# A change to a kernel

A Trainium2 kernel in Tile for eight cores. Each change is traced through the code before it is run; then its result is given, and at the end why.

## The inputs

From the reference program:

~~~python
D_MODEL = 1024
BATCH = 1
SEQ = 512
DEPTH = 1
CHUNK = 64
QUERY_BLOCK = 128
HEAD_DIM = 64
SB_HEADS = 8
RW_HEADS = 8
BRANCH_WIDTH = 512
N_BRANCHES = 2
DECAY_LORA = 64
ICLR_LORA = 64
GATE_LORA = 160
D_FF = 2816
CONV_WIDTH = 3
NORM_EPS = 1e-6
GN_EPS = 64e-5
SB_COLS = 3 * BRANCH_WIDTH
RW_COLS = 3 * BRANCH_WIDTH + DECAY_LORA + ICLR_LORA + GATE_LORA
GATE_COLS = N_BRANCHES * D_MODEL
IN_COLS = SB_COLS + RW_COLS + GATE_COLS
kernel_name = "stickbreak_rwkv7_gated_hybrid"
_drawn_inputs = setup_float32
def setup_float32(seed: int = 0) -> dict:
    key = jax.random.key(0)
    ks = jax.random.split(key, 26)
    L = DEPTH
    def nrm(k, shape, scale):
        return scale * jax.random.normal(k, shape, jnp.float32)
    def gain(k, shape):
        return 1.0 + 0.02 * jax.random.normal(k, shape, jnp.float32)
    return {
        "x": jax.random.normal(ks[0], (BATCH, SEQ, D_MODEL), jnp.float32),
        "attn_norm_g": gain(ks[1], (L, D_MODEL)),
        "w_in": nrm(ks[2], (L, D_MODEL, IN_COLS), D_MODEL ** -0.5),
        "q_norm_g": gain(ks[3], (L, HEAD_DIM)),
        "k_norm_g": gain(ks[4], (L, HEAD_DIM)),
        "rwkv_shift_mu": jax.random.uniform(ks[5], (L, RW_COLS), jnp.float32),
        "decay_base": jax.random.uniform(ks[6], (L, BRANCH_WIDTH), jnp.float32, minval=-6.0, maxval=1.0),
        "decay_up": nrm(ks[7], (L, DECAY_LORA, BRANCH_WIDTH), 0.5 * DECAY_LORA ** -0.5),
        "iclr_base": jax.random.uniform(ks[8], (L, BRANCH_WIDTH), jnp.float32, minval=-1.0, maxval=1.0),
        "iclr_up": nrm(ks[9], (L, ICLR_LORA, BRANCH_WIDTH), 0.5 * ICLR_LORA ** -0.5),
        "out_gate_up": nrm(ks[10], (L, GATE_LORA, BRANCH_WIDTH), GATE_LORA ** -0.5),
        "key_k": 0.85 + 0.02 * jax.random.normal(ks[11], (L, BRANCH_WIDTH), jnp.float32),
        "key_a": gain(ks[12], (L, BRANCH_WIDTH)),
        "bonus_rk": nrm(ks[13], (L, RW_HEADS, HEAD_DIM), 0.1),
        "group_norm_w": gain(ks[14], (L, BRANCH_WIDTH)),
        "group_norm_b": nrm(ks[15], (L, BRANCH_WIDTH), 0.02),
        "branch_gate_b": nrm(ks[16], (L, N_BRANCHES, D_MODEL), 0.02),
        "w_branch": nrm(ks[17], (L, N_BRANCHES, BRANCH_WIDTH, D_MODEL), BRANCH_WIDTH ** -0.5),
        "w_out": nrm(ks[18], (L, D_MODEL, D_MODEL), D_MODEL ** -0.5),
        "ffn_norm_g": gain(ks[19], (L, D_MODEL)),
        "w_ffn_up": nrm(ks[20], (L, D_MODEL, 2 * D_FF), D_MODEL ** -0.5),
        "ffn_conv_w": nrm(ks[21], (L, CONV_WIDTH, 2 * D_FF), CONV_WIDTH ** -0.5),
        "ffn_conv_b": nrm(ks[22], (L, 2 * D_FF), 0.02),
        "w_ffn_down": nrm(ks[23], (L, D_FF, D_MODEL), D_FF ** -0.5),
    }
def setup_float32(seed=0):
    import zlib
    import numpy as np
    out = dict(_drawn_inputs(seed))
    spreads = {}
    factors = {'attn_norm_g': 3.549,
     'q_norm_g': 200.0,
     'k_norm_g': 200.0,
     'decay_up': 7.688,
     'key_k': 200.0,
     'key_a': 8.0,
     'group_norm_w': 185.15,
     'group_norm_b': 191.933,
     'branch_gate_b': 8.0,
     'ffn_norm_g': 21.847,
     'ffn_conv_b': 22.493}
    for name, (base, spread) in spreads.items():
        noise = np.random.default_rng([zlib.crc32(name.encode()), seed]).standard_normal(out[name].shape)
        drawn = base * np.exp(spread * noise) if base else spread * noise
        out[name] = __import__('jax').numpy.asarray(drawn.astype(out[name].dtype))
    for name, factor in factors.items():
        out[name] = (out[name] * factor).astype(out[name].dtype)
    return out
def setup_inputs():
    return {k: jnp.asarray(v).astype(jnp.bfloat16) for k, v in setup_float32(0).items()}
~~~

## The kernel

This version passes the check below. Parts that the changes do not touch are left out, as marked.

~~~python
from contextlib import ExitStack
import numpy as np
import ml_dtypes
import concourse.bass as bass
import concourse.tile as tile
from concourse import mybir
GROUPS = [list(range(8))]
AF = mybir.ActivationFunctionType
ALU = mybir.AluOpType
BF = mybir.dt.bfloat16
F32 = mybir.dt.float32
NORM_EPS = 1e-6
# ... lines 13 to 15 left out
WARM0 = 7
WARM0B = 9
WARM1 = 4
# ... lines 19 to 28 stand in the diff
    return {
        "x": (None, c, None),
        "decay_base": (None, c),
# ... lines 32 to 76 left out
def kernel(tc, ins, outs):
    nc = tc.nc
    V, A, G, T = nc.vector, nc.scalar, nc.gpsimd, nc.tensor
    mm = T.matmul
# ... lines 81 to 85 left out
    with ExitStack() as es:
        P = es.enter_context(tc.sbuf_pool(name="sb", bufs=1))
        WK = es.enter_context(tc.sbuf_pool(name="wk", bufs=2))
# ... lines 89 to 91 left out
        es.enter_context(tc.manual_schedule(engines={mybir.EngineType.Activation, mybir.EngineType.SP, mybir.EngineType.PE, mybir.EngineType.DVE, mybir.EngineType.Pool}))
        def ps(name):
            return PR.tile([128, 512], F32, name=name, tag="bank")
        def pl(name):
            return PR.tile([128, 512], F32, name=name, tag="long", bufs=1)
        def pb(name):
            return PB.tile([128, 512], F32, name=name, tag="bank")
        def copy2(i, out, in_):
            if i == 0:
                V.tensor_copy(out=out, in_=in_)
            else:
                A.copy(out, in_)
# ... lines 104 to 110 left out
        def C(n):
            o, w = coff[n]
            return ct[:, o:o + w] if o < NC1 else ct2[:, o - NC1:o - NC1 + w]
        ident = C("ident")
# ... lines 115 to 123 left out
        rows = ("decay_base", "iclr_base", "key_k", "key_a", "bonus_rk", "group_norm_w", "group_norm_b")
# ... lines 125 to 129 left out
        H = P.tile([128, 8, 8, 64], BF, name="H", tag="H")
        es1 = ExitStack()
        cc1 = es1.enter_context(tc.collective(replica_groups=GROUPS, shared_outs=[H[:]], sems=2))
# ... lines 133 to 149 left out
        SET6, SET2, SET24, SET0 = "natural_log_exp_and_others", "sigmoid_and_others", "softplus", "exp_and_others"
# ... lines 151 to 166 left out
        V.tensor_copy(out=cG[:], in_=pg8[:].bitcast(BF)[:, 0:8])
# ... lines 168 to 172 left out
        def gather(cc, dst, src, make):
            for i in range(2):
                ks = slice(4 * i, 4 * i + 4)
                make(ks)
                inc = cc.remote_dma_broadcast_einops(dst[:, :, ks, :].rearrange("p r k t -> p r (k t)"), src[:, ks, :].rearrange("p k t -> p (k t)"), remote_sem=cc.sems[i], repeat="R p f -> S p R f")
                cc.wait_inc(cc.sems[i], inc, acquire=[dst[:, :, ks, :]])
# ... lines 179 to 200 left out
        V.tensor_copy(out=cB[:], in_=pc[:].bitcast(BF)[:, 0:4])
        omB = P.tile([128, 3], F32, name="omB")
        V.tensor_scalar(omB[:], cB[:, 0:3], -1.0, 1.0, ALU.mult, ALU.add)
        qkg = P.tile([128, 1], F32, name="qkg")
        V.tensor_copy(out=qkg[:], in_=cB[:, 3:4])
# ... lines 206 to 210 left out
        w_g = P.tile([128, 8, 128], BF, name="w_g")
        nc.sync.dma_start(out=w_g[:], in_=wi[:, :, 3200:3328])
        w_vg = P.tile([128, 8, 96], BF, name="w_vg")
        nc.sync.dma_start(out=w_vg[:, :, 0:64], in_=wi[:, :, bass.ds(pid * 64 + 1024, 64)])
        nc.sync.dma_start(out=w_vg[:, :, 64:96], in_=wi[:, :, 3328:3360])
        w_pg = P.tile([128, 2, 8, 128], BF, name="w_pg")
# ... lines 217 to 235 left out
        w_o = P.tile([128, 8, 1024], BF, name="w_o", tag="w_o")
# ... lines 237 to 253 left out
        def two(ap, n):
            return ap.unsqueeze(1).to_broadcast([128, 2, n])
        def v256(p):
            return p[:].rearrange("p (j c) -> p j c", j=2)
        def v128(p, o=0):
            return p[:, o:o + 256].rearrange("p (j c) -> p j c", j=2)
        cA = P.tile([128, 10], F32, name="cA")
        MU_R, MU_K, MU_V, DB, IB, KK, KA, BRK, GW, GB = [cA[:, i:i + 1] for i in range(10)]
# ... lines 262 to 264 left out
        for h in range(2):
            mm(pca[64 * h:64 * h + 64, 0:10], ra[:], ident[0:10, 0:10], start=True, stop=True)
# ... lines 267 to 272 stand in the diff
        B2 = lambda v: v.rearrange("p (j c) -> p j c", j=2)
        def r_wa():
            pwa = [ps("pwa0"), ps("pwa1")]
            a = WK.tile([128, 513], F32, name="shf", tag="shf")
            G.memset(a[:, 0:1], 0.0)
            r.xwa = P.tile([128, 512], BF, name="xwa")
            for kh in range(2):
                for h in range(2):
                    for k in range(4 * kh, 4 * kh + 4):
                        mm(pwa[h][:, 0:256], w_wa[:, k, :], H[:, 4 * h:4 * h + 4, k, :], start=k == 0, stop=k == 7)
            for h in range(2):
                c = slice(256 * h, 256 * h + 256)
                A.activation(a[:, 256 * h + 1:256 * h + 257], pwa[h][:, 0:256], AF.Copy, scale=cB[:, 0:1])
                V.scalar_tensor_tensor(r.xwa[:, c], pwa[h][:, 0:256], omB[:, 0:1], a[:, c], ALU.mult, ALU.add)
# ... lines 287 to 289 left out
        def r_k():
# ... lines 291 to 300 left out
        def r_ksh():
# ... lines 302 to 307 left out
        def r_u():
# ... lines 309 to 325 left out
        def r_r():
            r.pr = ps("prr")
            proj_packed(r.pr, w_rw[:, 0])
        def r_n():
            pn = ps("pn")
            mm(pn[:, 0:256], C("bd"), r.ksq[:], start=True, stop=True)
            r.rn = P.tile([128, 256], F32, name="rn", tag="rn")
            V.tensor_scalar(r.rn[:], pn[:, 0:256], 1e-24, None, ALU.max)
        def r_v():
            r.pv = pb("prv")
            proj_packed(r.pv, w_rw[:, 2])
        def r_E():
# ... lines 338 to 340 left out
            E2 = P.tile([128, 256], F32, name="E2")
# ... lines 342 to 349 left out
            r.AR = P.tile([128, 2, 256], BF, name="AR")
            r.Bt = P.tile([128, 2, 128], BF, name="Bt")
            r.Kt = P.tile([128, 2, 128], BF, name="Kt")
            r.Bh = P.tile([128, 2, 128], BF, name="Bh")
            r.Kh = P.tile([128, 2, 128], BF, name="Kh")
            bb = P.tile([128, 256], F32, name="bb", tag="bb")
            V.scalar_tensor_tensor(bb[:], kk[:], -1.0, r.ic[:], ALU.mult, ALU.mult)
            V.tensor_tensor(r.AR[:, :, 0:128], j2(kk), j2(E3), ALU.mult)
            V.tensor_tensor(r.Bt[:], j2(bb), j2(E1), ALU.mult)
            fk = P.tile([128, 256], F32, name="fk", tag="fk")
            G.tensor_scalar(fk[:], r.ic[:], KA, omKA[:], ALU.mult, ALU.add)
            r.k2 = P.tile([128, 256], F32, name="k2")
            G.tensor_tensor(r.k2[:], r.xk[:], fk[:], ALU.mult)
            shift_v(r.pr, 0, r.a, r.xr[:])
            r.E1, r.E2 = E1, E2
        def r_E2():
            V.tensor_tensor(r.AR[:, :, 128:256], j2(r.xr), j2(r.E2), ALU.mult)
            V.tensor_tensor(r.Kt[:], j2(r.k2), j2(r.E1), ALU.mult)
        def r_X():
# ... lines 369 to 379 stand in the diff
            r.Dg = P.tile([64, 8, 64], BF, name="Dg")
            G.tensor_tensor(r.Dg[:], ident[0:64, 0:64].unsqueeze(1).to_broadcast([64, 8, 64]), e4s[:].unsqueeze(2).to_broadcast([64, 8, 64]), ALU.mult)
            r.rk = P.tile([128, 256], BF, name="rk")
            G.tensor_tensor(r.rk[:], r.xr[:], r.k2[:], ALU.mult)
        r.NB, r.NK, r.GT, r.INT, r.N8 = [[None] * 2 for _ in range(5)]
        r.pb = [None] * 2
        r.NT = [None] * 2
        def r_A1():
            pa = [pl("pa0"), ps("pa1")]
            for j in range(2):
                for h in range(2):
                    hs = slice(64 * h, 64 * h + 64)
                    mm(pa[h][:, 128 * j:128 * j + 128], r.AR[hs, j, 0:128], r.Bt[hs, j, :], start=True, stop=True)
            for j in range(2):
                for h in range(2):
                    hs = slice(64 * h, 64 * h + 64)
                    mm(pa[h][:, 256 + 128 * j:384 + 128 * j], r.Bt[hs, j, :], r.AR[hs, j, 0:128], start=True, stop=True)
            msk = C("sl8su8").rearrange("p (u c) -> p u c", u=2).unsqueeze(2).to_broadcast([128, 2, 2, 128])
            for h in range(2):
                n8 = P.tile([128, 2, 2, 128], BF, name="n8%d" % h, tag="n8%d" % h)
                V.tensor_tensor(n8[:], pa[h][:].rearrange("p (u j c) -> p u j c", u=2, j=2), msk, ALU.mult)
                it = P.tile([128, 2, 128], BF, name="it%d" % h)
# ... lines 402 to 434 stand in the diff
            v = v256(p)
            n8 = r.N8[h]
# ... lines 437 to 440 left out
            V.tensor_tensor(t[:].rearrange("p j (u c) -> p (j u) c", u=2), p[:].rearrange("p (a c) -> p a c", c=128), ident.unsqueeze(1).to_broadcast([128, 4, 128]), ALU.add)
            r.IS[h] = t
        def r_q(h):
# ... lines 444 to 446 left out
            for j in range(2):
                mm(v[:, j, 128:256], t[:, j, 128:256], t[:, j, 0:128], start=True, stop=False)
                mm(v[:, j, 128:256], C("nident2"), t[:, j, 0:128], start=False, stop=True)
# ... lines 450 to 455 left out
        def r_x8(h):
# ... lines 457 to 465 left out
        def r_tok():
            pat = ps("pat")
            patb = pat[:].bitcast(BF)[:, 0:256].rearrange("p (j c) -> p j c", j=2)
            for j in range(2):
                T.transpose(patb[:, j, :], r.AR[:, j, 0:128], ident)
            pp = ps("ptv")
            v = v128(pp)
            for j in range(2):
                mm(v[:, j, :], j2(r.xv)[:, j, :], C("cent"), start=True, stop=True)
            r.Vt = P.tile([128, 2, 128], BF, name="Vt")
            A.copy(r.Vt[:], v)
            r.Rt = [P.tile([128, 2, 128], BF, name="Rt%d" % h) for h in range(2)]
            for h in range(2):
                A.copy(r.Rt[h][:, :, 0:64], patb[:, :, 64 * h:64 * h + 64])
        def r_z(m, h):
            p = ps("z%d" % h)
            v = v128(p)
# ... lines 483 to 489 stand in the diff
            p = ps("xn%d" % h)
            v = v256(p)
            x = r.X[h]
            for j in range(2):
                if not last:
                    mm(v[:, j, 0:128], C("ident2"), x[:, j, 0:128], start=True, stop=False)
                    mm(v[:, j, 0:128], x[:, j, 128:256], r.Z[h][:, j, :], start=False, stop=True)
                mm(v[:, j, 128:256], C("ident2"), x[:, j, 128:256], start=True, stop=False)
                mm(v[:, j, 128:256], r.Z[h][:, j, :], x[:, j, 128:256], start=False, stop=True)
            y = P.tile([128, 2, 256], BF, name="x%d_%d" % (m, h))
# ... lines 500 to 507 stand in the diff
            for h in range(2):
                v = B2(pp[:, 128 * h:128 * h + 128])
                for j in range(2):
                    mm(v[:, j, :], r.NK[h][:, j, 0:128], r.Vt[:, j, 64 * h:64 * h + 64], start=True, stop=True)
            for h in range(2):
                A.copy(r.Rt[h][:, :, 64:128], B2(pp[:, 128 * h:128 * h + 128]))
        def r_tk():
            pp = ps("ptm")
            tk = P.tile([128, 2, 2, 128], BF, name="tk")
            v = pp[:].bitcast(BF)[:, 0:512].rearrange("p (a j c) -> p a j c", a=2, j=2)
            for a, src in ((0, r.Bh), (1, r.Kh)):
                for j in range(2):
                    T.transpose(v[:, a, j, :], src[:, j, :], ident)
# ... lines 521 to 523 left out
        def r_qq(h):
# ... lines 525 to 531 left out
        def r_ee(h):
            p = ps("ee%d" % h)
            v = v128(p)
            for j in range(2):
                mm(v[:, j, :], ident, r.Rt[h][:, j, :], start=True, stop=False)
                mm(v[:, j, :], r.GT[h][:, j, :], r.Q[h][:, j, :], start=False, stop=True)
# ... lines 538 to 540 left out
        def r_wp(h):
            p = ps("wp%d" % h)
            v = v128(p)
            for j in range(2):
                mm(v[:, j, :], ident, r.Q[h][:, j, :], start=True, stop=False)
                mm(v[:, j, :], r.X[h][:, j, 128:256], r.Er[h][:, j, :], start=False, stop=True)
            w = P.tile([128, 2, 128], BF, name="wp%d" % h)
# ... lines 548 to 554 stand in the diff
                h, j = i // 2, i % 2
                for c in range(2):
                    cs = slice(64 * c, 64 * c + 64)
                    o = 256 + 64 * i
                    mm(r.pm[c][0:64, o:o + 64], r.Kk[cs, j, 64 * h:64 * h + 64], r.Vt[cs, j, 64 * h:64 * h + 64], start=i == 0, stop=True, skip_group_check=True)
        def r_mg():
            for i in range(4):
                h, j = i // 2, i % 2
                for c in range(2):
                    cs = slice(64 * c, 64 * c + 64)
                    p = r.pm[c]
                    mm(p[0:64, 64 * i:64 * i + 64], r.WP[h][cs, j, 0:64], r.Bk[cs, j, 64 * h:64 * h + 64], start=False, stop=True, skip_group_check=True)
            for i in range(4):
                h, j = i // 2, i % 2
                for c in range(2):
                    cs = slice(64 * c, 64 * c + 64)
# ... lines 571 to 583 stand in the diff
                hs = slice(64 * h, 64 * h + 64)
                for j in range(2):
                    mm(r.py[hs, 128 * j:128 * j + 128], r.Vt[:, j, hs], r.NK[h][:, j, 128:256], start=j == 0, stop=True, skip_group_check=True)
        def r_qt():
            pq = ps("pqt")
            for h in range(2):
                for j in range(2):
# ... lines 591 to 637 stand in the diff
            yn = P.tile([128, 256], F32, name="yn", tag="kk")
            V.tensor_tensor(rg[:], rg[:], s.gwg[:], ALU.mult)
            V.tensor_tensor(yn[:], r.py[:, 0:256], rg[:], ALU.mult)
            r.orw = P.tile([128, 512], BF, name="orw")
            for h in range(2):
                hs = slice(64 * h, 64 * h + 64)
                V.tensor_tensor(r.orw[64:128, 256 * h:256 * h + 256], yn[hs, :], r.t2[hs, :], ALU.add)
        def up_branch(n):
            ns = slice(64 * n, 64 * n + 64)
            for oc in range(8):
                for k in range(8):
                    mm(r.ups[n][:, oc, :], w_br[ns, k, 128 * oc:128 * oc + 128], OB[ns, k, :], start=oc == 0 and k == 0, stop=True, skip_group_check=True)
        def r_up():
# ... lines 651 to 655 left out
        def r_prs():
            V.tensor_tensor(r.prs[:], r.ups[0], GA[0][:], ALU.mult)
        def r_eg():
            p = r.pg1
            eg = P.tile([128, 512], F32, name="eg", tag="ug")
            V.tensor_scalar(eg[:], p[:], s.cC[:, 9:10], -80.0, ALU.add, ALU.max)
            A.activation(eg[:], eg[:], AF.Exp, scale=-1.0)
            A.activation(eg[:], eg[:], AF.Ln, bias=1.0)
            A.activation(s.gsd[1][:], eg[:].rearrange("p (r t) -> p r t", r=8), AF.Exp, scale=-1.0)
# ... lines 665 to 670 stand in the diff
        def s_qkA():
            s.qks = P.tile([128, 512], BF, name="qks", tag="qks")
# ... lines 673 to 681 stand in the diff
        def s_qT():
            s.qT = P.tile([64, 512], BF, name="qT")
            G.tensor_tensor(s.qT[:], s.qk0[0:64, :], s.qr[0:64, :], ALU.mult)
        def s_kT():
            s.kT = P.tile([64, 512], BF, name="kT")
# ... lines 687 to 713 stand in the diff
            for st in range(4):
# ... lines 715 to 759 stand in the diff
                mm(po[0:64, 128 * b:512], s.vS[:, b, :], s.wT[b], start=b == 0, stop=b == 3)
            s.osb = P.tile([64, 512], BF, name="osb", tag="vTs")
            V.tensor_copy(out=s.osb[:], in_=po[0:64, :])
        def s_cc():
            pcc = ps("pcc")
            T.transpose(pcc[:].bitcast(BF)[:, 0:34], rc[:], ident[0:34, 0:34])
# ... lines 766 to 770 left out
            s.gsd = [P.tile([128, 8, 64], BF, name="gsd%d" % n, tag="gsd%d" % n) for n in range(2)]
            r.prs = P.tile([128, 8, 64], BF, name="prs")
# ... lines 773 to 783 stand in the diff
            A.preload_act_table_set(SET0)
            t0 = P.tile([128, 512], BF, name="t0")
            A.activation(t0[:], s.xg0[:], AF.Tanh, scale=0.5)
            t1g = P.tile([128, 512], BF, name="t1g")
            A.activation(t1g[64:96, :], s.xg1[64:96, :], AF.Tanh, scale=0.5)
            gate_out(0, s.ug)
            s.sg0 = P.tile([128, 512], BF, name="sg0")
            s.sg1 = P.tile([128, 512], BF, name="sg1")
# ... lines 792 to 806 stand in the diff
            send(0, OB[0:64], s.osb[:].rearrange("p (r t) -> p r t", r=8), "R p S t -> S p R t")
        def send(i, dst, src, pat):
            inc = r.cc.remote_dma_broadcast_einops(dst, src, remote_sem=r.cc.sems[i], rearrange=pat)
            r.cc.wait_inc(r.cc.sems[i], inc, acquire=[dst])
        es3 = ExitStack()
        def x_R():
            send(1, OB[64:128], r.orw[64:128, :].rearrange("p (r t) -> p r t", r=8), "R p S t -> S p R t")
        def x_G(n):
# ... lines 815 to 821 stand in the diff
        cC = s.cC
        pr = P.tile([128, 8, 64], BF, name="pr", tag="gsd")
# ... lines 824 to 828 left out
        for g in range(2):
            gs = slice(4 * g, 4 * g + 4)
            V.tensor_tensor(pr[:, gs], r.ups[1][:, gs], GA[1][:, gs], ALU.mult)
            V.tensor_tensor(mx[:, gs], pr[:, gs], r.prs[:, gs], ALU.add)
            for i in range(2):
                for oc in range(4 * i, 4 * i + 4):
                    for k in range(4 * g, 4 * g + 4):
                        mm(p2[i][:, 64 * (oc % 4):64 * (oc % 4) + 64], w_o[:, k, 128 * oc:128 * oc + 128], mx[:, k, :], start=oc % 4 == 0 and k == 0, stop=True, skip_group_check=True)
# ... lines 837 to 840 left out
        pm = ps("pm")
# ... lines 842 to 851 left out
        with tc.collective(replica_groups=GROUPS, shared_outs=[H2[:]], sems=2) as cc2:
            gather(cc2, H2, h2, lambda ks: V.tensor_tensor(h2[:, ks], x2g[:, ks], r2[:].unsqueeze(1).to_broadcast([128, 4, 64]), ALU.mult))
        x2b = P.tile([128, 8, 64], BF, name="x2b", tag="is0")
        A.copy(x2b[:], x2[:])
        pxt = ps("pxt")
        pxv = pxt[:].bitcast(BF)
        for k in range(8):
            T.transpose(pxv[0:64, 128 * k:128 * k + 128], x2b[:, k, :], ident)
        x2t = P.tile([64, 1024], BF, name="x2t", tag="xg1")
        V.tensor_copy(out=x2t[:], in_=pxv[0:64, :])
# ... lines 862 to 865 left out
        PF = es.enter_context(tc.psum_pool(name="pf", bufs=6))
        PD = es.enter_context(tc.psum_pool(name="pd", bufs=2))
# ... lines 868 to 883 stand in the diff
            up(0, i, hf, range(4))
        def ffn(hh, i):
# ... lines 886 to 888 left out
            for hf in range(2):
# ... lines 890 to 892 left out
                u = WK.tile([128, 256], F32, name="u%d" % hf, tag="u%d" % hf)
                A.activation(u[0:n, :], p[0:n, c:c + 256], AF.Identity, scale=cC[0:n, c0 + 4:c0 + 5], bias=cC[0:n, 28 + 2 * i + hf:29 + 2 * i + hf])
                for d in (1, 2):
                    lo = d if hh == 0 else 0
                    V.scalar_tensor_tensor(u[0:n, lo:256], p[0:n, c + lo - d:c + 256 - d], cC[0:n, c0 + 4 - 2 * d:c0 + 5 - 2 * d], u[0:n, lo:256], ALU.mult, ALU.add)
# ... lines 898 to 901 left out
        def down(q, fq=None):
# ... lines 903 to 911 left out
            for o in order:
# ... lines 913 to 916 left out
                if o[1] == 2:
                    copy2(o[0], part[:, q, 512 * o[0]:512 * o[0] + 512], ps[o[0]][:])
            inc = 0
            for o in range(2):
                os = slice(64 * o, 64 * o + 64)
                inc += cc.remote_dma_broadcast_einops(ex[os, q], part[os, q], remote_sem=cc.sems[q], rearrange="R (S p) (f n) -> S (p f) R n", sizes={"S": 8, "f": 8})
            cc.wait_inc(cc.sems[q], inc, acquire=[ex[:, q]])
        def finish(q):
            p = (PD if q in (1, 2) else PF).tile([128, 512], F32, name="pd", tag="d" if q in (1, 2) else "f")
            for r in range(8):
                mm(p[:, 0:128], ident, ex[:, q, r, :], start=r == 0, stop=r == 7)
# ... lines 928 to 934 stand in the diff
                t0 = 128 * q + 64 * o
                nc.sync.dma_start(out=outs[0][0, t0:t0 + 64, :].rearrange("(r t) (f n) -> (t f) r n", r=8, f=4), in_=fins[q][32 * o:32 * o + 32])
# ... lines 937 to 948 left out
~~~

## The check

Each version is built for the chip and then run in the instruction-level simulator with its race detector on. The run must end, and the outputs must be finite and agree with the reference within bounds. A version can fail by a data race, a semaphore race, a deadlock, NaN or inf, wrong values, a read of memory that it has not written, or a refusal by the build. The simulator fills memory that was never written with NaN and refuses most reads of bytes that still belong to an earlier tile. Tile gives a tile its slot at its first write; tiles of one tag take their slots in the order in which the code first writes them, while other ready work may be reordered; a deadlock over slots is found when the kernel is built. The race detector takes semaphore waits and drains, with what follows from them, as order. Queue order serves between TensorE's matmuls and transposes, except in the row-tile case below; on another engine it does not order a compute instruction's write after an earlier compute instruction's read, whatever the distance. It also counts as data races, when nothing orders them, two engines on one PSUM bank and 32-partition quadrant, reads included; two matmuls from different row tiles of one tiling mode into one bank and quadrant; and two Pool instructions in which different Q7 cores both read or both write the same 16 partitions, the cores being counted from each operand's start partition. A wait on an engine's compute instruction covers its earlier compute instructions. Most reads of SBUF or PSUM bytes last written under another tensor's name are refused, padding included.

## Change 1, to the kernel above

~~~diff
--- before.py
+++ after.py
@@ -19,10 +19,11 @@
 WARM2 = 2
 WARM3 = 1
 ORDER = """
-r_wa r_k r_ksh r_u r_r r_n r_v s_qkP r_E s_qkA r_A1 s_pg0:0
-r_s:0 r_s:1 s_pg0:1 s_nrm r_nb r_q:0 r_q:1 r_X s_vg:0 s_qT s_kT r_x8:0 r_x8:1 s_vg:1 r_E2 r_tok r_z:16:0 r_z:16:1 s_g:0 r_A2 r_x:16:0 r_x:16:1 s_g:1 r_nk r_z:32:0 r_z:32:1 s_vS s_zz r_G
-r_av r_x:32:0 r_x:32:1 s_sp s_cc r_tk r_qq:0 r_qq:1 s_t0 r_kv r_ee:0 r_ee:1 s_C:0 r_wp:0 r_wp:1 s_C:1 r_mg r_y1 r_qt
-r_ch:0 r_ch:1 s_C:2 r_ch:2 s_C:3 r_ch:3 s_C:4 r_ch:4 s_C:5 r_ch:5 s_C:6 s_e s_gate r_ch:6 r_bo s_av x_O x_G:0 r_fin r_up x_R r_eg r_prs x_G:1
+r_wa r_k r_ksh r_u r_r r_n r_v s_qkP r_E s_qkA r_A1 s_g:0 s_g:1 r_s:0 r_s:1 s_g:2 r_nt:0 r_nt:1 r_q:0 s_nrmP r_q:1 s_g:3
+r_x8:0 r_x8:1 r_z:16:0 r_z:16:1 r_E2 r_X s_vg:0 s_nrmA s_vg:1 r_x:16:0 r_x:16:1 s_gA r_G1 s_qT s_kT s_vg:2 r_z:32:0 r_z:32:1 r_nk:0 s_vg:3
+r_x:32:0 r_x:32:1 r_tok r_nk:1 s_vgA s_pg0:0 s_cc r_av r_A2:0 r_A2:1 r_tk s_pg0:1 r_qq:0 r_qq:1 s_pg0:2 s_vS r_ee:0 r_ee:1 s_pg0:3 r_G2 s_t0 r_wp:0 r_wp:1 s_zz:0 s_zz:1 r_kv
+s_ld24 r_mg s_zz:2 s_zz:3 r_y1 r_qt s_sp r_ch:0 r_ch:1 r_bo r_ch:2 s_gate r_ch:3 s_C:0 s_C:1 r_ch:4 s_C:2 r_ch:5 s_C:3 r_ch:6 s_C:4 s_C:7 s_eB r_fin1 s_C:5 s_C:6 s_C:8 s_C:9 s_eA r_fin2
+s_av x_O x_G:0 r_pg1 r_up x_R r_eg r_prs x_G:1
 """
 def input_shard_spec():
     c = ("core_a", "core_b", "hbm")
@@ -267,6 +268,8 @@
         V.tensor_copy(out=cA[:], in_=pca[:, 0:10])
         V.tensor_scalar(omA[:], cA[:, 0:3], -1.0, 1.0, ALU.mult, ALU.add)
         V.tensor_scalar(omKA[:], KA, -1.0, 1.0, ALU.mult, ALU.add)
+        brkm = P.tile([128, 128], BF, name="brkm")
+        G.tensor_scalar(brkm[:], C("bd"), BRK, None, ALU.mult)
         class NS:
             pass
         r, s = NS(), NS()
@@ -369,11 +372,13 @@
             a = shift_a(r.pv, 2)
             r.xv = P.tile([128, 256], BF, name="xv")
             shift_v(r.pv, 2, a, r.xv[:])
-        def r_G():
+        def r_G1():
             E4 = r.E2[:].rearrange("p (c t) -> p c t", t=64)[:, :, 63:64]
             e4b = E4.to_broadcast([128, 4, 64])
             G.tensor_tensor(c4(r.Bh), c4(r.Bt), e4b, ALU.mult)
             G.tensor_tensor(c4(r.Kh), c4(r.Kt), e4b, ALU.mult)
+        def r_G2():
+            E4 = r.E2[:].rearrange("p (c t) -> p c t", t=64)[:, :, 63:64]
             e4s = P.tile([64, 8], F32, name="e4s")
             for h in range(2):
                 G.tensor_copy(out=e4s[:, 4 * h:4 * h + 4], in_=E4[64 * h:64 * h + 64, :, 0])
@@ -402,33 +407,28 @@
                 G.tensor_tensor(it[:], n8[:, 1], two(ident, 128), ALU.add)
                 r.INT[h], r.N8[h] = it, n8
             r.pb = pa
-        def r_nb():
-            for h in (1, 0):
-                nt = P.tile([128, 2, 128], BF, name="nt%d" % h)
-                V.tensor_tensor(nt[:], v128(r.pb[h], 256), two(C("su64iu64")[:, 0:128], 128), ALU.mult)
-                gt = P.tile([128, 2, 128], BF, name="gt%d" % h)
-                G.tensor_tensor(gt[:], nt[:], two(ident, 128), ALU.subtract)
-                r.GT[h] = gt
-        def r_A2():
-            p = [ps("pb%d" % h) for h in range(2)]
-            for j in range(2):
-                for h in range(2):
-                    hs = slice(64 * h, 64 * h + 64)
-                    mm(p[h][:, 128 * j:128 * j + 128], r.Bt[hs, j, :], r.AR[hs, j, 128:256], start=True, stop=True)
-            for h in range(2):
-                nb = P.tile([128, 2, 128], BF, name="nb%d" % h)
-                V.tensor_tensor(nb[:], v128(p[h]), two(C("su64iu64")[:, 128:256], 128), ALU.mult)
-                r.NB[h] = nb
-        def r_nk():
-            p = [ps("pkm%d" % h) for h in range(2)]
-            for j in range(2):
-                for h in range(2):
-                    hs = slice(64 * h, 64 * h + 64)
-                    mm(p[h][:, 256 * j:256 * j + 256], r.Kt[hs, j, :], r.AR[hs, j, :], start=True, stop=True)
-            for h in range(2):
-                nk = P.tile([128, 2, 256], BF, name="nk%d" % h)
-                V.tensor_tensor(nk[:], B2(p[h][:]), two(C("su64iu64"), 256), ALU.mult)
-                r.NK[h] = nk
+        def r_nt(h):
+            nt = P.tile([128, 2, 128], BF, name="nt%d" % h)
+            V.tensor_tensor(nt[:], v128(r.pb[h], 256), two(C("su64iu64")[:, 0:128], 128), ALU.mult)
+            gt = P.tile([128, 2, 128], BF, name="gt%d" % h)
+            G.tensor_tensor(gt[:], nt[:], two(ident, 128), ALU.subtract)
+            r.GT[h] = gt
+        def r_A2(h):
+            p = ps("pb%d" % h)
+            hs = slice(64 * h, 64 * h + 64)
+            for j in range(2):
+                mm(p[:, 128 * j:128 * j + 128], r.Bt[hs, j, :], r.AR[hs, j, 128:256], start=True, stop=True)
+            nb = P.tile([128, 2, 128], BF, name="nb%d" % h)
+            V.tensor_tensor(nb[:], v128(p), two(C("su64iu64")[:, 128:256], 128), ALU.mult)
+            r.NB[h] = nb
+        def r_nk(h):
+            p = ps("pkm%d" % h)
+            hs = slice(64 * h, 64 * h + 64)
+            for j in range(2):
+                mm(p[:, 256 * j:256 * j + 256], r.Kt[hs, j, :], r.AR[hs, j, :], start=True, stop=True)
+            nk = P.tile([128, 2, 256], BF, name="nk%d" % h)
+            V.tensor_tensor(nk[:], B2(p[:]), two(C("su64iu64"), 256), ALU.mult)
+            r.NK[h] = nk
         r.IS, r.X4T, r.IQ, r.X, r.Z = [[None] * 2 for _ in range(5)]
         def r_s(h):
             p = ps("s%d" % h)
@@ -483,7 +483,7 @@
             for j in range(2):
                 mm(v[:, j, :], r.GT[h][:, j, :], r.X[h][:, j, 0:128], start=True, stop=True)
             z = P.tile([128, 2, 128], BF, name="z%d_%d" % (m, h))
-            V.tensor_copy(out=z[:], in_=v)
+            copy2(h, z[:], v)
             r.Z[h] = z
         def r_x(m, h):
             last = m == 32
@@ -500,8 +500,7 @@
             if last:
                 V.tensor_tensor(y[:, :, 128:256], v[:, :, 128:256], two(C("m%d" % m)[:, 128:256], 128), ALU.mult)
             else:
-                for u in (slice(0, 128), slice(128, 256)):
-                    V.tensor_tensor(y[:, :, u], v[:, :, u], two(C("m%d" % m)[:, u], 128), ALU.mult)
+                V.tensor_tensor(y[:], v, two(C("m%d" % m), 256), ALU.mult)
             r.X[h] = y
         def r_av():
             pp = ps("pav")
@@ -548,7 +547,18 @@
             V.tensor_copy(out=w[:], in_=v)
             r.WP[h] = w
         r.pm = [None] * 2
-        r.MT, r.GG = [None] * 2, [None] * 2
+        r.MT = [P.tile([128, 4, 128], BF, name="mt%d" % c) for c in range(2)]
+        r.GG = [P.tile([128, 4, 64], F32, name="gg%d" % c) for c in range(2)]
+        r.St = [None] + [P.tile([128, 128], BF, name="st%d" % c) for c in range(1, 8)]
+        r.QT = P.tile([128, 512], BF, name="QT")
+        def pads():
+            for c in range(2):
+                G.memset(r.MT[c][:], 0.0)
+                G.memset(r.GG[c][64:128], 0.0)
+            G.memset(r.QT[64:128, :], 0.0)
+            for t in r.St[1:]:
+                G.memset(t[:], 0.0)
+        pads()
         def r_kv():
             r.pm = [ps("mg0"), ps("mg1")]
             for i in range(4):
@@ -571,13 +581,11 @@
                     p = r.pm[c]
                     o = 256 + 64 * i
                     mm(p[0:64, o:o + 64], r.Bk[cs, j, 64 * h:64 * h + 64], r.WP[h][cs, j, 64:128], start=False, stop=True, skip_group_check=True)
-            for c in range(2):
+            V.tensor_copy(out=r.St[1][0:64, 0:64], in_=r.pm[0][0:64, 256:320])
+            for c in (1, 0):
                 p = r.pm[c]
-                mt = P.tile([64, 4, 64], BF, name="mt%d" % c)
-                gg = P.tile([64, 4, 64], F32, name="gg%d" % c, tag="bb" if c == 0 else "fk")
-                V.tensor_tensor(mt[:], p[0:64, 0:256].rearrange("p (i c) -> p i c", c=64), r.Dg[:].rearrange("p (i c) t -> p i c t", c=2)[:, :, c, :], ALU.add)
-                A.copy(gg[:], p[0:64, 256:512].rearrange("p (i c) -> p i c", c=64))
-                r.MT[c], r.GG[c] = mt, gg
+                V.tensor_tensor(r.MT[c][0:64, :, 0:64], p[0:64, 0:256].rearrange("p (i c) -> p i c", c=64), r.Dg[:].rearrange("p (i c) t -> p i c t", c=2)[:, :, c, :], ALU.add)
+                A.copy(r.GG[c][0:64], p[0:64, 256:512].rearrange("p (i c) -> p i c", c=64))
         def r_y1():
             r.py = pl("py")
             for h in range(2):
@@ -591,47 +599,41 @@
                     o = pq[0:64, 256 * h + 128 * j:256 * h + 128 * j + 128]
                     mm(o, C("sel")[:, 64 * h:64 * h + 64], r.AR[:, j, 128:256], start=True, stop=False)
                     mm(o, r.WP[h][:, j, 0:64], r.NB[h][:, j, :], start=False, stop=True)
-            r.QT = P.tile([64, 512], BF, name="QT", tag="qks")
-            V.tensor_copy(out=r.QT[:], in_=pq[0:64, :])
+            A.copy(r.QT[0:64, :], pq[0:64, :])
             for h in range(2):
                 hs = slice(64 * h, 64 * h + 64)
                 for j in range(2):
                     mm(r.py[hs, 128 * j:128 * j + 128], r.WP[h][:, j, 64:128], r.NB[h][:, j, :], start=False, stop=True, skip_group_check=True)
-        r.St = [None] * 8
+        def r_yc(ch):
+            h, j, c = ch // 4, (ch // 2) % 2, ch % 2
+            o = 128 * j + 64 * c
+            mm(r.py[:, o:o + 64], r.St[ch][:], r.QT[:, 64 * ch:64 * ch + 64], start=False, stop=True, skip_group_check=True)
+        def half(ch):
+            return slice(64 * (ch // 4), 64 * (ch // 4) + 64)
         def r_ch(ch):
             i, c = ch // 2, ch % 2
-            t = P.tile([64, 64], BF, name="st%d" % (ch + 1))
-            if ch == 0:
-                V.tensor_copy(out=t[:], in_=r.GG[0][:, 0, :])
-            else:
+            if ch > 0:
                 p = ps("chain")
-                mm(p[0:64, 0:64], r.MT[c][:, i, :], r.St[ch][:], start=True, stop=True)
-                V.tensor_tensor(t[:], p[0:64, 0:64], r.GG[c][:, i, :], ALU.add)
-            r.St[ch + 1] = t
-            nx = ch
-            if nx > 0:
-                h, j, c = nx // 4, (nx // 2) % 2, nx % 2
-                hs = slice(64 * h, 64 * h + 64)
-                mm(r.py[hs, 128 * j + 64 * c:128 * j + 64 * c + 64], r.St[nx][:], r.QT[:, 64 * nx:64 * nx + 64], start=False, stop=True, skip_group_check=True)
+                mm(p[:, 0:64], r.MT[c][:, i, :], r.St[ch][:, half(ch)], start=True, stop=True)
+                V.tensor_tensor(r.St[ch + 1][:, half(ch + 1)], p[:, 0:64], r.GG[c][:, i, :], ALU.add)
+                r_yc(ch)
         def r_bo():
-            brkm = P.tile([128, 128], BF, name="brkm")
-            G.tensor_scalar(brkm[:], C("bd"), BRK, None, ALU.mult)
             pbo = ps("pbo")
             mm(pbo[:, 0:256], brkm[:], r.rk[:], start=True, stop=True)
             r.t1 = P.tile([128, 256], F32, name="t1", tag="lm")
             V.tensor_tensor(r.t1[:], pbo[:, 0:256], r.xv[:], ALU.mult)
-            r.t2 = P.tile([128, 256], F32, name="t2", tag="rn")
-            G.tensor_scalar(r.t2[:], r.t1[:], GB, None, ALU.add)
-            G.tensor_tensor(r.t2[:], r.t2[:], s.gate[:], ALU.mult)
-        def r_fin():
-            mm(r.py[64:128, 192:256], r.St[7][:], r.QT[:, 448:512], start=False, stop=True, skip_group_check=True)
-            r.pg1 = pb("ppg1")
-            proj_half(r.pg1[:], w_pg[:, 1], 0)
+        def r_fin1():
+            r_yc(7)
             ysq = P.tile([128, 256], BF, name="ysq")
             A.activation(ysq[:], r.py[:, 0:256], AF.Square)
-            pv = ps("pv")
-            mm(pv[:, 0:256], C("bd"), ysq[:], start=True, stop=True)
-            proj_half(r.pg1[:], w_pg[:, 1], 1)
+            r.pvar = ps("pv")
+            mm(r.pvar[:, 0:256], C("bd"), ysq[:], start=True, stop=True)
+        def r_pg1():
+            r.pg1 = pb("ppg1")
+            for half in range(2):
+                proj_half(r.pg1[:], w_pg[:, 1], half)
+        def r_fin2():
+            pv = r.pvar
             rg = P.tile([128, 256], F32, name="rg", tag="sg")
             A.activation(rg[:], pv[:, 0:256], AF.Ln, scale=1.0 / 64, bias=epsg[:])
             A.activation(rg[:], rg[:], AF.Exp, scale=-0.5)
@@ -665,6 +667,9 @@
         def proj_half(dst, w, half):
             for k in range(4 * half, 4 * half + 4):
                 mm(dst, w[:, k, :], H[:, :, k, :], start=k == 0, stop=k == 7)
+        def proj_quarter(dst, w, q):
+            for k in (2 * q, 2 * q + 1):
+                mm(dst, w[:, k, :], H[:, :, k, :], start=k == 0, stop=k == 7)
         def s_qkP():
             s.pqk = pb("pqk")
             proj_full(s.pqk[:], w_sb)
@@ -673,9 +678,11 @@
             A.activation(s.qks[:], s.pqk[:], AF.Square)
             s.qk0 = P.tile([128, 512], F32, name="qk0")
             A.activation(s.qk0[:], s.pqk[:], AF.Copy, scale=qkg[:])
-        def s_nrm():
-            pms = pb("pms")
-            mm(pms[:], C("bd"), s.qks[:], start=True, stop=True)
+        def s_nrmP():
+            s.pms = pb("pms")
+            mm(s.pms[:], C("bd"), s.qks[:], start=True, stop=True)
+        def s_nrmA():
+            pms = s.pms
             s.qr = P.tile([128, 512], F32, name="qr", tag="qr")
             A.activation(s.qr[:], pms[:], AF.Ln, scale=1.0 / 64, bias=epsn[:])
             A.activation(s.qr[:], s.qr[:], AF.Exp, scale=-0.5)
@@ -687,27 +694,25 @@
             G.tensor_tensor(s.kT[:], s.qk0[64:128, :], s.qr[64:128, :], ALU.mult)
         def shift_full(pp, rows, c, out):
             a = WK.tile([128, 513], F32, name="shf", tag="shf")
-            b = WK.tile([128, 512], F32, name="shg", tag="shg", bufs=1)
             G.memset(a[rows, 0:1], 0.0)
             A.activation(a[rows, 1:513], pp[rows, :], AF.Copy, scale=cB[rows, c:c + 1])
-            A.activation(b[rows, :], pp[rows, :], AF.Copy, scale=omB[rows, c:c + 1])
-            G.tensor_tensor(out, a[rows, 0:512], b[rows, :], ALU.add)
-        def s_vg(half):
-            if half == 0:
+            V.scalar_tensor_tensor(out, pp[rows, :], omB[rows, c:c + 1], a[rows, 0:512], ALU.mult, ALU.add)
+        def s_vg(q):
+            if q == 0:
                 s.pg1 = pb("pg1")
-            proj_half(s.pg1[0:96, :], w_vg, half)
-            if half == 1:
-                s.vTs = P.tile([64, 512], BF, name="vTs", tag="vTs")
-                A.copy(s.vTs[:], s.pg1[0:64, :])
-                s.xg1 = P.tile([128, 512], F32, name="xg1", tag="xg1")
-                shift_full(s.pg1, slice(64, 96), 2, s.xg1[64:96, :])
-        def s_g(half):
-            if half == 0:
+            proj_quarter(s.pg1[0:96, :], w_vg, q)
+        def s_vgA():
+            s.vTs = P.tile([64, 512], BF, name="vTs", tag="vTs")
+            A.copy(s.vTs[:], s.pg1[0:64, :])
+            s.xg1 = P.tile([128, 512], F32, name="xg1", tag="xg1")
+            shift_full(s.pg1, slice(64, 96), 2, s.xg1[64:96, :])
+        def s_g(q):
+            if q == 0:
                 s.pg0 = pb("pg0")
-            proj_half(s.pg0[:], w_g, half)
-            if half == 1:
-                s.xg0 = P.tile([128, 512], F32, name="xg0", tag="xg0")
-                shift_full(s.pg0, slice(0, 128), 1, s.xg0[:])
+            proj_quarter(s.pg0[:], w_g, q)
+        def s_gA():
+            s.xg0 = P.tile([128, 512], F32, name="xg0", tag="xg0")
+            shift_full(s.pg0, slice(0, 128), 1, s.xg0[:])
         def s_vS():
             pvs = pb("pvs")
             pvv = pvs[:].bitcast(BF)[:, 0:256].rearrange("p (s c) -> p s c", s=4)
@@ -715,45 +720,48 @@
                 T.transpose(pvv[:, st, :], s.vTs[:, 128 * st:128 * st + 128], ident[0:64, 0:64])
             s.vS = P.tile([128, 4, 64], BF, name="vS")
             A.copy(s.vS[:], pvv)
-        def s_zz():
-            s.za, s.zb, s.zc = pb("za"), pb("zb"), pb("zc")
-            s.zT = [s.za[:], s.zb[:, 0:384], s.zc[:, 0:256], s.zb[:, 384:512]]
-            for b in range(4):
-                mm(s.zT[b], s.kT[:, 128 * b:128 * b + 128], s.qT[:, 128 * b:512], start=b < 3, stop=True, skip_group_check=b == 3)
-                mm(s.zT[b][:, 0:128], ident, C("maskneg"), start=False, stop=True, skip_group_check=True)
-            s.tri = P.tile([128, 128], F32, name="tri")
-            G.tensor_copy(out=s.tri[:], in_=C("ntri"))
-            s.nones = P.tile([128, 128], F32, name="nones")
-            G.memset(s.nones[:], -1.0)
+        s.tri = P.tile([128, 128], F32, name="tri")
+        s.nones = P.tile([128, 128], F32, name="nones")
+        def s_zz(b):
+            if b == 0:
+                s.za, s.zb, s.zc = pb("za"), pb("zb"), pb("zc")
+                s.zT = [s.za[:], s.zb[:, 0:384], s.zc[:, 0:256], s.zb[:, 384:512]]
+                G.tensor_copy(out=s.tri[:], in_=C("ntri"))
+                G.memset(s.nones[:], -1.0)
+            mm(s.zT[b], s.kT[:, 128 * b:128 * b + 128], s.qT[:, 128 * b:512], start=b < 3, stop=True, skip_group_check=b == 3)
+            mm(s.zT[b][:, 0:128], ident, C("maskneg"), start=False, stop=True, skip_group_check=True)
+        def s_ld24():
+            A.preload_act_table_set(SET24)
         def s_sp():
-            A.preload_act_table_set(SET24)
             na = P.tile([128, 512], F32, name="nla", tag="nla")
             nb = P.tile([128, 512], F32, name="nlb", tag="nlb")
             ncc = P.tile([128, 256], F32, name="nlc")
             A.activation(nb[:], s.zb[:], AF.Softplus)
             A.activation(ncc[:], s.zc[:, 0:256], AF.Softplus)
             A.activation(na[:], s.za[:], AF.Softplus)
-            s.nl = [na[:], nb[:, 0:384], ncc[:], nb[:, 384:512]]
+            A.preload_act_table_set(SET6)
+            s.nl = nl = [na[:], nb[:, 0:384], ncc[:], nb[:, 384:512]]
+            s.u1 = P.tile([128, 256], F32, name="u1s")
+            s.u0 = P.tile([128, 384], F32, name="u0s")
+            G.tensor_tensor(s.u1[:, 128:256], nl[2][:, 128:256], nl[3], ALU.add)
+            G.tensor_copy(out=s.u1[:, 0:128], in_=nl[2][:, 0:128])
+            G.tensor_tensor(s.u0[:, 128:384], nl[1][:, 128:384], s.u1[:], ALU.add)
+            G.tensor_copy(out=s.u0[:, 0:128], in_=nl[1][:, 0:128])
         def s_C(i):
             nl = s.nl
-            if i == 0:
-                s.u1 = P.tile([128, 256], F32, name="u1s")
-                s.u0 = P.tile([128, 384], F32, name="u0s")
-                G.tensor_tensor(s.u1[:, 128:256], nl[2][:, 128:256], nl[3], ALU.add)
-                G.tensor_copy(out=s.u1[:, 0:128], in_=nl[2][:, 0:128])
-                G.tensor_tensor(s.u0[:, 128:384], nl[1][:, 128:384], s.u1[:], ALU.add)
-                G.tensor_copy(out=s.u0[:, 0:128], in_=nl[1][:, 0:128])
-            b, w, src = [(3, 0, nl[3]), (2, 1, nl[3]), (2, 0, nl[2]), (1, 1, s.u1[:]), (1, 0, nl[1]), (0, 0, nl[0]), (0, 1, s.u0[:])][i]
-            mm(s.zT[b][:, 128 * w:], s.nones[:] if w else s.tri[:], src, start=False, stop=True, skip_group_check=True)
-        def s_e():
-            wa = P.tile([128, 512], BF, name="wa", tag="x80")
+            b, w, src, o, n = [(3, 0, nl[3], 0, 128), (2, 1, nl[3], 0, 128), (2, 0, nl[2], 0, 256), (1, 0, nl[1], 0, 256), (1, 0, nl[1], 256, 128),
+                               (0, 0, nl[0], 0, 256), (0, 0, nl[0], 256, 256), (1, 1, s.u1[:], 0, 256), (0, 1, s.u0[:], 0, 256), (0, 1, s.u0[:], 256, 128)][i]
+            mm(s.zT[b][:, 128 * w + o:128 * w + o + n], s.nones[:] if w else s.tri[:], src[:, o:o + n], start=False, stop=True, skip_group_check=True)
+        def s_eB():
             wb = P.tile([128, 512], BF, name="wb", tag="x81")
             wc = P.tile([128, 256], BF, name="wc")
             A.activation(wb[:], s.zb[:], AF.Exp)
             A.activation(wc[:], s.zc[:, 0:256], AF.Exp)
+            s.wT = [None, wb[:, 0:384], wc[:], wb[:, 384:512]]
+        def s_eA():
+            wa = P.tile([128, 512], BF, name="wa", tag="x80")
             A.activation(wa[:], s.za[:], AF.Exp)
-            A.preload_act_table_set(SET6)
-            s.wT = [wa[:], wb[:, 0:384], wc[:], wb[:, 384:512]]
+            s.wT[0] = wa[:]
         def s_av():
             po = pb("po")
             for b in range(4):
@@ -773,11 +781,11 @@
         def gate_out(n, p):
             A.activation(s.gsl[:, n, :], p[:], AF.Tanh, scale=0.5, bias=s.hb[:, n:n + 1])
             G.tensor_scalar(s.gsd[n][:], s.gsl[:, n, :].rearrange("p (r t) -> p r t", r=8), 0.5, 0.5, ALU.mult, ALU.add)
-        def s_pg0(half):
-            if half == 0:
+        def s_pg0(q):
+            if q == 0:
                 s.ppg0 = pb("ppg0")
-            proj_half(s.ppg0[:], w_pg[:, 0], half)
-            if half == 1:
+            proj_quarter(s.ppg0[:], w_pg[:, 0], q)
+            if q == 3:
                 s.ug = P.tile([128, 512], F32, name="ug", tag="ug")
                 A.copy(s.ug[:], s.ppg0[:])
         def s_t0():
@@ -792,15 +800,18 @@
             G.tensor_scalar(s.sg0[:], t0[:], 0.5, 0.5, ALU.mult, ALU.add)
             G.tensor_scalar(s.sg1[64:96, :], t1g[64:96, :], 0.5, 0.5, ALU.mult, ALU.add)
         def s_gate():
-            pgt = pb("pgt")
+            pgt = ps("pgt")
             for h in range(2):
                 o = pgt[64 * h:64 * h + 64, 0:256]
                 mm(o, ogu[:, 0, :], s.sg0[:, 256 * h:256 * h + 256], start=True, stop=False)
                 mm(o, ogu[64:96, 1, :], s.sg1[64:96, 256 * h:256 * h + 256], start=False, stop=True)
             s.gate = P.tile([128, 256], F32, name="gate", tag="E3")
-            V.tensor_copy(out=s.gate[:], in_=pgt[:, 0:256])
+            A.copy(s.gate[:], pgt[:, 0:256])
             s.gwg = P.tile([128, 256], F32, name="gwg", tag="ls")
-            G.tensor_scalar(s.gwg[:], s.gate[:], GW, None, ALU.mult)
+            A.activation(s.gwg[:], pgt[:, 0:256], AF.Copy, scale=GW)
+            r.t2 = P.tile([128, 256], F32, name="t2", tag="rn")
+            G.tensor_scalar(r.t2[:], r.t1[:], GB, None, ALU.add)
+            G.tensor_tensor(r.t2[:], r.t2[:], s.gate[:], ALU.mult)
         GA = [P.tile([128, 8, 64], BF, name="GA%d" % n) for n in range(2)]
         def x_O():
             r.cc = es3.enter_context(tc.collective(replica_groups=GROUPS, shared_outs=[OB[:], GA[0][:], GA[1][:]], sems=4))
@@ -815,7 +826,7 @@
             send(2 + n, GA[n][:], s.gsd[n][:], "R p S f -> S p R f")
             if n == 1:
                 es3.close()
-        steps = {f.__name__: f for f in (r_wa, r_k, r_ksh, r_u, r_r, r_n, r_v, r_E, r_E2, r_X, r_G, r_A1, r_nb, r_A2, r_nk, r_s, r_q, r_x8, r_tok, r_z, r_x, r_av, r_tk, r_qq, r_ee, r_wp, r_kv, r_mg, r_y1, r_qt, r_ch, r_bo, r_fin, r_up, r_prs, r_eg, s_qkP, s_qkA, s_nrm, s_qT, s_kT, s_vg, s_g, s_vS, s_zz, s_sp, s_C, s_e, s_av, s_cc, s_pg0, s_t0, s_gate, x_O, x_R, x_G)}
+        steps = {f.__name__: f for f in (r_wa, r_k, r_ksh, r_u, r_r, r_n, r_v, r_E, r_E2, r_X, r_G1, r_G2, r_A1, r_nt, r_A2, r_nk, r_s, r_q, r_x8, r_tok, r_z, r_x, r_av, r_tk, r_qq, r_ee, r_wp, r_kv, r_mg, r_y1, r_qt, r_yc, r_ch, r_bo, r_fin1, r_pg1, r_fin2, r_up, r_prs, r_eg, s_qkP, s_qkA, s_nrmP, s_nrmA, s_qT, s_kT, s_vg, s_vgA, s_g, s_gA, s_vS, s_zz, s_ld24, s_sp, s_C, s_eB, s_eA, s_av, s_cc, s_pg0, s_t0, s_gate, x_O, x_R, x_G)}
         for step in ORDER.split():
             name, *args = step.split(":")
             steps[name](*[int(a) for a in args])
@@ -868,16 +879,17 @@
         act = P.tile([128, 3, 512], BF, name="act")
         pf = [[PF.tile([128, 512], F32, name="pf", tag="f") for hf in range(2)] for i in range(3)]
         part = P.tile([128, 4, 1024], BF, name="part", tag="w_br")
-        fins = [P.tile([64, 8, 256], BF, name="fin%d" % q) for q in range(4)]
+        exf = P.tile([128, 8192], BF, name="ex", tag="w_o")
+        ex = exf[:, 0:4096].rearrange("p (q r n) -> p q r n", q=4, r=8)
+        fins = [exf[64 * (q // 2):64 * (q // 2) + 64, 4096 + 2048 * (q % 2):6144 + 2048 * (q % 2)].rearrange("p (r n) -> p r n", r=8) for q in range(4)]
         res = P.tile([64, 8, 128], BF, name="res")
-        ex = P.tile([128, 4, 8, 128], BF, name="ex", tag="w_o")
         sh = [P.tile([128, 128], BF, name="sh%d" % q) for q in range(4)]
         def up(hh, i, hf, ks):
             n = 128 if i < 2 else 96
             c = 256 * hh
             for k in ks:
                 mm(pf[i][hf][0:n, c:c + 256], w_up[:, hf, k, 128 * i:128 * i + n], H2[:, 4 * hh:4 * hh + 4, k, :], start=k == 0, stop=k == 7)
-        cc = es.enter_context(tc.collective(replica_groups=GROUPS, shared_outs=[ex[:], res[:]] + [f[:] for f in fins], sems=9))
+        cc = es.enter_context(tc.collective(replica_groups=GROUPS, shared_outs=[exf[:], res[:]], sems=9))
         inc = cc.remote_dma_broadcast_einops(res[:], x2t[:], remote_sem=cc.sems[8], rearrange="R (S p) (f n) -> S (p f) R n", sizes={"S": 8, "f": 8})
         cc.wait_inc(cc.sems[8], inc, acquire=[res[:]])
         for i, hf in ((0, 0), (0, 1), (1, 0)):
@@ -928,7 +940,7 @@
             for o in range(2):
                 os = slice(64 * o, 64 * o + 64)
                 V.tensor_tensor(sh[q][os, :], p[os, 0:128], res[:, 2 * q + o, :], ALU.add)
-            fin = fins[q][:]
+            fin = fins[q]
             inc = cc.remote_dma_broadcast_einops(fin, sh[q][:], remote_sem=cc.sems[4 + q], repeat="R (p e) n -> S p R (e n)", sizes={"e": 2})
             cc.wait_inc(cc.sems[4 + q], inc, acquire=[fin])
             for o in range(2):
~~~

### Trace

1. Hunks in order.
   - ORDER: re-sequenced and split into finer steps.
   - `brkm`: moved to the front on Pool.
   - `r_G`: split into `r_G1`/`r_G2`.
   - `r_nb`, `r_A2`, `r_nk`: made per h, PR banks.
   - `r_z`: uses `copy2`. `r_x`: one wide multiply.
   - `MT`, `GG`, `St`, `QT`: full 128-partition tiles, zeroed by `pads()`.
   - `r_mg`, `r_qt`, `r_ch`, `r_yc`, `r_fin*`: rewritten on them.
   - `shift_full`: second term on V; `shg` gone.
   - Projections go by quarters. `s_zz`, `s_sp`, `s_C`, `s_e` are split.
   - `s_gate`: a PR bank, two ACT reads, and `t2`.
   - Tail: `fins` become views of `exf`, tag "w_o".

2. ORDER, producers before consumers.
   - GT from `r_nt` precedes `r_z:16`. `r_E2` writes `AR[:, :, 128:256]` and `Kt` before `r_G1`, `r_nk:0` and `r_A2`.
   - `r_X` gives `xv` before `r_tok`. `r_tok` and both `r_nk` precede `r_av`. `r_G1` precedes `r_tk`, which precedes `r_kv`.
   - `r_G2` (Dg, rk) precedes `r_mg` and `r_bo`. `r_A2` (NB) precedes `r_qt`.
   - `s_gA` and `s_vgA` precede `s_t0`; `s_cc` and `s_pg0:3` also precede it. `r_bo` writes `r.t1` before `s_gate` reads it.
   - Every name in ORDER is in the new `steps` dict with the right argument count.

3. Slots of PB: can an allocation need a release that comes later? The bufs line is left out, but three suffice.
   - `prv`, `pqk`, then `pg0` after `s_qkA` releases `pqk`; `pms` takes that place; `r_X` releases `prv` before `s_vg:0`.
   - `s_nrmA`, `s_gA` and `s_vgA` empty the rest. Then come `ppg0` and `pvs`, both copied out before `s_zz:0` takes za, zb, zc.
   - `po` follows `s_eB` and `s_eA`. Passing `s_zz` already needs three at once, so three exist.
   - In PR, `pm` is now live only from `r_kv` to `r_mg`. `pa1` is live past `r_s:0` and `r_s:1`, as many as before. `pvar` spans `s_C:5` to `s_eA`, which allocate no PR bank.
   - "long" holds pa0 until `r_nt:0`, then py. No cycle.

4. Padded chain: who writes the bytes of rows and columns 64:128?
   - `G.memset(r.MT[c][:], 0.0)`, `G.memset(r.GG[c][64:128], 0.0)`, `G.memset(r.QT[64:128, :], 0.0)` and the `St` memsets cover them. The active parts come from V and A.
   - `r_mg` writes `St[1][0:64, 0:64]` from `pm[0][0:64, 256:320]`, the old `GG[0][:, 0, :]`.
   - ch=1: `half(1)`=0:64, `p[:, 0:64]` is 128 rows, of which 64:128 are zero because MT columns 64:128 are zero. GG rows 64:128 are zero too. `St[2][:, 0:64]` is whole.
   - ch=3: reads `St[3][:, 0:64]`, writes `St[4][:, 64:128]`. ch=4 reads that half.
   - ch=6 writes St[7]; `r_yc(7)` uses it. The values equal the old ones.

5. `r_yc` now writes all 128 rows of py where the old code wrote one half. Does it disturb the other half?
   - For ch=1 (o=64) St columns 64:128 are zero, so rows 64:128 get +0. For ch=5 the zero half is rows 0:64.
   - An add needs the written-bits set: `r_y1` wrote every row and both j columns with `start=j==0`, clearing only its own quadrants, as the Trainium skill's PSUM page states for `first_mm`. The bits are set and the add is harmless.

6. Pool cores: is `GG[64:128]` by cores 0–3 a race with the neighbouring full-width `MT` memset by cores 0–7? The passing code runs `s.sg0[:]` then `s.sg1[64:96, :]` on Pool in just that relation on separate tiles. The padded halves are written once by Pool and never by Pool again.
   - The E2 reads of `r_G1` (full) and `r_G2` (rows 64:128) were adjacent in the old `r_G`; now they stand further apart.
   - `shf` reuse: the narrow memset in `s_vgA` hits bytes an earlier wide memset wrote, but the slot release waits on the V reader, which waited on that earlier memset. Closed.

7. PSUM readers. `shift_full`: V reads `pp` and also `a`, which A made from `pp`, so V follows A on that bank. In `r_mg` V and A share `pm[c]`; Tile's bank-level dependencies serialize them. In `r_fin2`, V's read of py needs `rg`, made by A after its Square. `r_A2(h)` and `r_nk(h)` keep one row tile per bank.

8. New ACT writers in `s_gate`, tags "E3" and "ls": could an earlier ACT read of the old "ls" tile be unordered? The chain t0 (A) → sg0 (Pool) → pgt (PE) → gate (A) puts all ACT work before `s_t0` behind a wait. `A.activation(..., AF.Copy, scale=GW)` has the form already used with `cB`.

9. Softplus branch.
   - zb: `zT[1]` starts the bank, then `zT[3]` with start False overwrites cleared bits. The order of b is still 0..3.
   - `s_C`: b=3 by 0; b=2 by 1 and 2; b=1 by 3 (0:256), 4 (256:384), 7 (128:384); b=0 by 5, 6 (0:512) and 8, 9 (128:512). The old spans are covered exactly once.
   - `s_eB` follows 0–4 and 7; `s_eA` follows 5, 6, 8, 9.
   - Tables: SET24 covers only copies and Softplus, then SET6 serves Exp, Ln and the Square it served before.

10. Tail. `exf` is 8192×2 = 16384 bytes, equal to `w_o` (8×1024×2), so the slot does not grow. `ex` uses columns 0:4096. `fins` 0 and 1 use rows 0:64 at 4096 and 6144, 2 and 3 the same on rows 64:128: disjoint. The collective shares `exf[:]`, so the waits on `w_o` readers cover the added bytes. `fins[q][32*o:32*o+32]` stays within 64 rows. Lines 937 to 948 are left out.

11. Space: four 4096-byte `fins` and `shg` go. The padded tiles add about 2048 (GG) + 1024 (MT) + 896 (St) + 1024 (QT). The total falls.

12. `r_x` now writes both 128-column halves in one multiply; its matmuls fill both when not last. `r_z` on A for h=1 writes a fresh tile. `half` in `r_pg1` is local and does not hide the function elsewhere.

13. No step leaves a fault. The riskiest new access is the full-height add of `r_yc` into py with padded St and QT; the `pads()` memsets and the full coverage of `r_y1` close it. Forecast: the version passes, with residual doubt in hidden pool sizes and Pool core rules.

Verdict before the run: it passes the check (chance of passing: 80 in 100).

### Result

The version passed the check.

## Why change 1 passed

A near version deadlocked:

~~~text
concourse.bass_interp.DeadlockException: Deadlock detected!
Tile pg1_545 (needed by I-546, InstMatmult from kernel.py::672) is waiting for a slot of tag 'bank' of pool 'pb' (bufs=3); all of that tag's slots are held by pg0_474, pms_514, prv_397.
If the tiles on a line above must be live at the same time, raise bufs= for their tag or give some of them another tag.
Core 0, ins I-547, InstMatmult from kernel.py::672 deadlocked waiting for instruction I-546, InstMatmult from kernel.py::672 to start in instruction I-547
Core 0, ins I-549, InstMatmult from kernel.py::484 deadlocked waiting for instruction I-547, InstMatmult from kernel.py::672 to start in instruction I-549
[cut]
~~~

From that version to this one:

~~~diff
--- before.py
+++ after.py
@@ -21,5 +21,5 @@
 ORDER = """
 r_wa r_k r_ksh r_u r_r r_n r_v s_qkP r_E s_qkA r_A1 s_g:0 s_g:1 r_s:0 r_s:1 s_g:2 r_nt:0 r_nt:1 r_q:0 s_nrmP r_q:1 s_g:3
-r_x8:0 r_x8:1 s_vg:0 r_z:16:0 r_z:16:1 r_E2 r_X s_nrmA s_vg:1 r_x:16:0 r_x:16:1 s_gA r_G1 s_qT s_kT s_vg:2 r_z:32:0 r_z:32:1 r_nk:0 s_vg:3
+r_x8:0 r_x8:1 r_z:16:0 r_z:16:1 r_E2 r_X s_vg:0 s_nrmA s_vg:1 r_x:16:0 r_x:16:1 s_gA r_G1 s_qT s_kT s_vg:2 r_z:32:0 r_z:32:1 r_nk:0 s_vg:3
 r_x:32:0 r_x:32:1 r_tok r_nk:1 s_vgA s_pg0:0 s_cc r_av r_A2:0 r_A2:1 r_tk s_pg0:1 r_qq:0 r_qq:1 s_pg0:2 s_vS r_ee:0 r_ee:1 s_pg0:3 r_G2 s_t0 r_wp:0 r_wp:1 s_zz:0 s_zz:1 r_kv
 s_ld24 r_mg s_zz:2 s_zz:3 r_y1 r_qt s_sp r_ch:0 r_ch:1 r_bo r_ch:2 s_gate r_ch:3 s_C:0 s_C:1 r_ch:4 s_C:2 r_ch:5 s_C:3 r_ch:6 s_C:4 s_C:7 s_eB r_fin1 s_C:5 s_C:6 s_C:8 s_C:9 s_eA r_fin2
~~~

The version holds because every new PSUM allocation finds a released slot; the place that the near version shows is tag `bank` of pool `pb`. The near version's message gives `bufs=3`.

`prv` holds one slot until `r_X` has read it; `pg0` holds one until `s_gA`; `pms` takes the place of `pqk` and holds it until `s_nrmA`. So `pg1`, first written by `s_vg:0`, needs `r_X` done.

The near version put `s_vg:0` before `r_z:16:0 r_z:16:1 r_E2 r_X`. Its message says `pg1_545` waits while `pg0_474, pms_514, prv_397` hold all three slots, and that I-549, the `r_z` matmul, is stuck behind I-547. With the PE listed under `manual_schedule`, its code order is kept. The rest of the cycle follows. The bodies of `shift_a` and `shift_v`, which read `prv` in `r_X`, are left out, but by the Trainium skill's PSUM page only VectorE and ScalarE can read PSUM. Both are listed there too, and on each a `copy2(h, z[:], v)` copy, which needs those matmuls, stands before `r_X`.

Here the line reads `r_z:16:0 r_z:16:1 r_E2 r_X s_vg:0`, so no matmul that leads to the release of `prv` is queued behind the one that needs its slot. The rule, that a slot must be freed by work not queued behind its waiter, comes from the message and the printed order.

On a chip. No chip run of this version is shown, and a pass in the simulator leaves that open.

The trace in hindsight. Step 3 decided it: "`r_X` releases `prv` before `s_vg:0`" is exactly the order that the near version lacked. Its "three exist" was inferred because the pool line is left out; the message confirms `bufs=3`. Step 3 followed code order only and did not spell out the PE, ACT and DVE queue cycle that makes that order necessary. Recounted: the padded tiles add 2048 + 1024 + 896 + 1024 = 4992 bytes, while four 4096-byte `fins` and the 2048-byte `shg` go; the `s_C` pieces cover each old span once. Step 6 closed the Pool memsets by likeness to `sg0` and `sg1`; the pass settles that for the checker, and also the hidden pool sizes.

To carry over. When steps on in-order engines are re-sequenced, list the tiles holding each PSUM slot at every first write, and check that the release of the slot needs no instruction queued behind that write on the same engine.
